# A change to a kernel

A Trainium2 kernel in Tile for eight cores. Each change is traced through the code before it is run; then its result is given, and at the end why.

## The inputs

From the reference program:

~~~python
D_MODEL = 2048
BATCH = 1
SEQ = 256
DEPTH = 1
N_META = 16
MIX_WIDTH = D_MODEL
POOL_WIDTH = MIX_WIDTH // 2
CONV_WIDTH = MIX_WIDTH - POOL_WIDTH
POOL_WINDOWS = (2, 4, 8, 16)
N_POOL_GROUPS = len(POOL_WINDOWS)
POOL_GROUP_DIM = POOL_WIDTH // N_POOL_GROUPS
CONV_HEADS = 8
CONV_KSIZE = 31
IN_WIDTH = POOL_WIDTH + 2 * CONV_WIDTH
PEER_HEADS = 8
PEER_NKEYS = 128
PEER_EXPERTS = PEER_NKEYS * PEER_NKEYS
PEER_QDIM = 256
PEER_HALF = PEER_QDIM // 2
PEER_TOPK = 16
PEER_ROWS = 16
RMS_EPS = 1e-6
LN_EPS = 1e-5
kernel_name = "hymba_pool_conformer_peer_block"
_drawn_inputs = setup_float32
def setup_float32(seed: int = 0) -> dict:
    key = jax.random.key(0)
    ks = jax.random.split(key, 20)
    f32 = jnp.float32
    D, L = D_MODEL, DEPTH
    def nrm(k, shape, scale):
        return jax.random.normal(k, shape, f32) * scale
    return {
        "x": nrm(ks[0], (BATCH, SEQ, D), 1.0),
        "meta_tokens": nrm(ks[1], (N_META, D), 1.0),
        "mix_norm_g": 1.0 + nrm(ks[2], (L, D), 0.02),
        "w_in": nrm(ks[3], (L, D, IN_WIDTH), D ** -0.5),
        "pool_w": nrm(ks[4], (L, N_POOL_GROUPS, POOL_GROUP_DIM, POOL_GROUP_DIM), POOL_GROUP_DIM ** -0.5),
        "pool_scale": 1.0 + nrm(ks[5], (L, POOL_WIDTH), 0.02),
        "conv_dw_w": nrm(ks[6], (L, CONV_KSIZE, CONV_WIDTH), CONV_KSIZE ** -0.5),
        "conv_dw_b": nrm(ks[7], (L, CONV_WIDTH), 0.02),
        "conv_ln_g": 1.0 + nrm(ks[8], (L, CONV_WIDTH), 0.02),
        "conv_ln_b": nrm(ks[9], (L, CONV_WIDTH), 0.02),
        "conv_pw_w": nrm(ks[10], (L, CONV_WIDTH, CONV_WIDTH), CONV_WIDTH ** -0.5),
        "conv_pw_b": nrm(ks[11], (L, CONV_WIDTH), 0.02),
        "w_out": nrm(ks[12], (L, MIX_WIDTH, D), MIX_WIDTH ** -0.5),
        "ffn_norm_g": 1.0 + nrm(ks[13], (L, D), 0.02),
        "peer_wq": nrm(ks[14], (L, D, PEER_HEADS * PEER_QDIM), D ** -0.5),
        "peer_keys": nrm(ks[15], (L, PEER_HEADS, 2, PEER_NKEYS, PEER_HALF), PEER_HALF ** -0.5),
        "peer_down": nrm(ks[16], (L, PEER_EXPERTS, D), D ** -0.5),
        "peer_up": nrm(ks[17], (L, PEER_EXPERTS, D), 0.5),
        "final_norm_g": 1.0 + nrm(ks[18], (D,), 0.02),
    }
def setup_float32(seed=0):
    import zlib
    import numpy as np
    out = dict(_drawn_inputs(seed))
    spreads = {}
    factors = {}
    for name, (base, spread) in spreads.items():
        noise = np.random.default_rng([zlib.crc32(name.encode()), seed]).standard_normal(out[name].shape)
        drawn = base * np.exp(spread * noise) if base else spread * noise
        out[name] = __import__('jax').numpy.asarray(drawn.astype(out[name].dtype))
    for name, factor in factors.items():
        out[name] = (out[name] * factor).astype(out[name].dtype)
    return out
def setup_inputs():
    return {k: jnp.asarray(v).astype(jnp.bfloat16) for k, v in setup_float32(0).items()}
~~~

## The kernel

This version passes the check below. Parts that the changes do not touch are left out, as marked.

~~~python
from contextlib import ExitStack
from concourse import mybir
import concourse.bass as bass
BF = mybir.dt.bfloat16
F32 = mybir.dt.float32
U32 = mybir.dt.uint32
ALU = mybir.AluOpType
AF = mybir.ActivationFunctionType
AX = mybir.AxisListType
X8 = ("core_a", "core_b", "hbm")
RG = [list(range(8))]
P = 128
D = 2048
T = 256
NM = 16
TT = T + NM
RMS_EPS = 1e-6
LN_EPS = 1e-5
NEG = -3.0e38
DEPTH = 3
RING = 6
WQ_AT = (8, 9, 10, 11)
def input_shard_spec():
    return {
        "conv_dw_w": (None, None, X8),
        "conv_dw_b": (None, X8),
        "pool_scale": (None, X8),
        "conv_pw_w": (None, None, X8),
        "conv_pw_b": (None, X8),
        "w_out": (None, None, X8),
        "ffn_norm_g": (None, X8),
        "final_norm_g": (X8,),
        "peer_wq": (None, None, X8),
        "peer_keys": (None, X8, None, None, None),
        "peer_down": (None, X8, None),
        "peer_up": (None, X8, None),
    }
def kernel(tc, ins, outs):
# ... lines 39 to 43 left out
    SYNC = mybir.DependencyInfo(mybir.DependencyClass.Sync, mybir.DependencyReason.DATA)
    chain = []
    class Ordered:
        def __init__(self, eng):
            self.eng = eng
        def __getattr__(self, op):
            f = getattr(self.eng, op)
            def call(*args, **kw):
                return tc.keep_in_program_order(f(*args, **kw))
            return call
    pe, dve, act_, pool, sp = (Ordered(e) for e in (nc.tensor, nc.vector, nc.scalar, nc.gpsimd, nc.sync))
    act_.preload_act_table(AF.Silu)
    def load(dst, src, paced=True):
        i = sp.dma_start(out=dst, in_=src)
        if paced:
            if len(chain) >= DEPTH:
                tc.add_manual_dep(i.ins, chain[-DEPTH].ins.name, SYNC, reason="pace loads")
            chain.append(i)
        return i
    with tc.sbuf_pool(name="persist", bufs=1) as pp:
        def T1(shape, dt, name):
            return pp.tile(shape, dt, name=name)
# ... lines 66 to 73 left out
        V16 = lambda t: t[:].bitcast(BF)
        dT = T1([P, 8, 2048], F32, "dT")
        dTv = dT[:].rearrange("p k e -> p (k e)").bitcast(BF).rearrange("p (k e two) -> p k e two", k=8, two=2)
        gel = [T1([P, 2048], BF, f"gel{a}") for a in range(2)]
        act = [T1([P, 16, P], BF, f"act{a}") for a in range(2)]
        wq = T1([P, 16, 256], BF, "wq")
        keysT = T1([P, 2, P], F32, "keysT")
        h2t = T1([P, 2, 256], F32, "h2t")
        gfin = T1([P, 256], F32, "gfin")
        rs3 = T1([P, 2], F32, "rs3")
        ident = T1([P, P], BF, "ident")
        identf = T1([P, P], F32, "identf")
        onesf = T1([P, P], F32, "onesf")
        onesb = T1([P, 1], BF, "onesb")
# ... lines 88 to 90 left out
        def rsqrt(ap, n):
            pool.tensor_tensor(ap, ap, mhalf[:, 0:n], ALU.pow)
        with tc.collective(replica_groups=RG, sems=16,
                           shared_outs=[t[:] for t in f1 + b1 + f3 + bk]) as cc, ExitStack() as ctx:
            sems = list(cc.sems)
            sent = {}
            def gather(dst, src, k):
                sent[k] = dst, cc.remote_dma_broadcast_einops(dst, src, remote_sem=sems[k], repeat="R p f -> S p R f")
            def scatter(dst, src, k):
                sent[k] = dst, cc.remote_dma_broadcast_einops(dst, src, remote_sem=sems[k],
                                                              rearrange="R p S f -> S p R f")
            def arrive(k):
                dst, n = sent[k]
                cc.wait_inc(sems[k], n, acquire=[dst])
            ptp = ctx.enter_context(tc.psum_pool(name="ptp", bufs=2))
            with tc.psum_pool(name="pfl", bufs=2) as pfl, tc.psum_pool(name="pmm", bufs=4) as pmm:
                ring = []
                wqsrc = ins["peer_wq"][0].rearrange("(r p two) c -> p r (two c)", p=P, two=2)
                dnt = pp.tile([P, RING, 512], F32, name="dnt")
                evac = [0]
                late_loads = []
                def next_piece():
                    n = len(ring)
                    if n == 32:
                        return
                    if n in WQ_AT:
                        q = WQ_AT.index(n)
                        load(wq[:, 4 * q:4 * q + 4].rearrange("p (r two) c -> p r (two c)", two=2),
                             wqsrc[:, 2 * q:2 * q + 2])
                    i, b = n // 2, n % 2
                    load(dnt[:, n % RING, :].bitcast(BF), ins["peer_down"][0, i * P:(i + 1) * P, b * 1024:(b + 1) * 1024])
                    ring.append(n)
                def fill(cnt, engines="DA", defer=False):
                    todo = []
                    for _ in range(cnt):
                        n = evac[0]
                        if n == 32:
                            break
                        evac[0] += 1
                        i, b = n // 2, n % 2
                        t = pfl.tile([P, 512], F32, name="tf")
                        for k in range(4):
                            pe.transpose(t[:, k * P:(k + 1) * P], dnt[:, n % RING, k * P:(k + 1) * P], identf[:])
                        todo.append((t[:].rearrange("p (k e) -> p k e", k=4),
                                     dT[:, b * 4:(b + 1) * 4, i * P:(i + 1) * P], engines[n % len(engines)]))
                        if not defer:
                            drain(todo)
                    return todo
                def drain(todo):
                    while todo:
                        src, dst, eng = todo.pop(0)
                        if eng == "A":
                            act_.copy(dst, src)
                        else:
                            dve.tensor_copy(dst, src)
                        next_piece()
                        if late_loads:
                            late_loads[0](2 if len(ring) < 32 else 4)
                def MM():
                    return pmm.tile([P, 512], F32, name="mm")
                def TP():
                    return ptp.tile([P, 1024], BF, name="tp")
                hg = lambda a, k: V16(f3[a])[:, k // 2, (k % 2) * P:(k % 2 + 1) * P]
                def scores(a):
                    arrive(4 + a)
                    st3 = T1([P, 1], F32, f"st3{a}")
                    dve.tensor_reduce(st3[:], f3[a][:, :, 128:129].rearrange("p r s -> p s r"), AX.X, ALU.add)
                    dve.tensor_scalar(rs3[:, a:a + 1], st3[:], 1.0 / D, RMS_EPS, ALU.mult, ALU.add)
                    rsqrt(rs3[:, a:a + 1], 1)
                    qT = pp.tile([P, 2, P], F32, name="qT")
                    pq = MM()
                    for q in range(2):
                        for k in range(16):
                            pe.matmul(pq[:, q * P:(q + 1) * P], wq[:, k, q * P:(q + 1) * P], hg(a, k),
                                             start=(k == 0), stop=(k == 15))
                    act_.copy(qT[:], pq[:, 0:256].rearrange("p (a b) -> p a b", a=2))
                    s = T1([P, 2, P], F32, f"s{a}")
                    ps = MM()
                    for q in range(2):
                        pe.matmul(ps[:, q * P:(q + 1) * P], qT[:, q, :], keysT[:, q, :], start=True, stop=True)
                    act_.activation(s[:], ps[:, 0:256].rearrange("p (q n) -> p q n", q=2), AF.Copy,
                                         scale=rs3[:, a:a + 1])
                    return s
                def top16(vals, idx, src, tmp):
                    dve.max(out=vals[:, 0:8], in_=src)
                    dve.match_replace(tmp, vals[:, 0:8], src, NEG)
                    dve.max(out=vals[:, 8:16], in_=tmp)
                    dve.max_index(idx[:, 0:8], vals[:, 0:8], src)
                    dve.max_index(idx[:, 8:16], vals[:, 8:16], tmp)
                pack = [T1([P, 3, 16], BF, f"pack{a}") for a in range(2)]
# ... lines 181 to 183 left out
                def lists(a, s):
                    s2 = work[:].rearrange("p (q n) -> p q n", q=2)
                    for q in range(2):
                        top16(v[a][:, q], vi[a][:, q], s[:, q], s2[:, q])
                def route(a):
                    tv = T1([P, 16], F32, f"tv{a}")
                    pos = T1([P, 16], U32, f"pos{a}")
                    cand = pp.tile([P, 256], F32, name="cand")
                    cand2 = work
                    dve.tensor_tensor(cand[:].rearrange("p (i j) -> p i j", i=16),
                                      v[a][:, 0, :].unsqueeze(2).to_broadcast([P, 16, 16]),
                                      v[a][:, 1, :].unsqueeze(1).to_broadcast([P, 16, 16]), ALU.add)
                    top16(tv[:], pos[:], cand[:], cand2[:])
                    nm = T1([P, 1], F32, f"nm{a}")
                    dve.tensor_scalar(nm[:], tv[:, 0:1], -0.5, None, ALU.mult)
                    ex = T1([P, 16], F32, f"ex{a}")
                    act_.activation(ex[:], tv[:], AF.Tanh, scale=0.5, bias=nm[:])
                    den = T1([P, 16], F32, f"den{a}")
                    sm = T1([P, 1], F32, f"sm{a}")
                    vif = T1([P, 2, 16], BF, f"vif{a}")
                    ji = T1([P, 2, 16], U32, f"ji{a}")
                    jf = T1([P, 2, 16], BF, f"jf{a}")
                    eq = work[:].bitcast(BF).rearrange("p (q i j) -> p q i j", q=2, i=16)
                    dve.tensor_copy(vif[:], vi[a][:])
                    dve.tensor_scalar(ji[:, 0, :], pos[:], 4, None, ALU.logical_shift_right)
                    dve.tensor_scalar(ji[:, 1, :], pos[:], 15, None, ALU.bitwise_and)
                    dve.tensor_copy(jf[:], ji[:])
                    for q in range(2):
                        dve.tensor_tensor(eq[:, q], jf[:, q].unsqueeze(2).to_broadcast([P, 16, 16]),
                                          iota[:, 0:16].unsqueeze(1).to_broadcast([P, 16, 16]), ALU.is_equal)
                        dve.tensor_tensor(eq[:, q], eq[:, q],
                                          vif[:, q].unsqueeze(1).to_broadcast([P, 16, 16]), ALU.mult)
                        with nc.allow_low_precision("indices below 128 are exact"):
                            dve.tensor_reduce(pack[a][:, q, :], eq[:, q], AX.X, ALU.add)
                    dve.tensor_scalar(den[:], ex[:], -1.0, 1.0, ALU.mult, ALU.add)
                    dve.reciprocal(den[:], den[:])
                    dve.scalar_tensor_tensor(ex[:], ex[:], 1.0, den[:], ALU.add, ALU.mult, accum_out=sm[:])
                    dve.reciprocal(sm[:], sm[:])
                    dve.tensor_scalar(pack[a][:, 2, :], ex[:], sm[:], None, ALU.mult)
                def send_routes(a):
                    t = TP()
                    pe.transpose(t[0:48, 0:P], pack[a][:].rearrange("p v k -> p (v k)"), ident[:])
                    dve.tensor_copy(pk[a][:], t[0:48, 0:P])
                    n = 0
                    for w in range(3):
                        n += cc.remote_dma_broadcast_einops(bk[a][:, w, :], pk[a][w * 16:(w + 1) * 16, :],
                                                            remote_sem=sems[6 + a], repeat="R k t -> S (R k) t")
                    sent[6 + a] = bk[a][:], n
                GSs = wq[:].rearrange("p (a s h) t -> p a s (h t)", a=2, s=8)
                def gates_mine(a):
                    arrive(6 + a)
                    mine = T1([P, 3, 16], F32, f"mine{a}")
                    dve.tensor_copy(mine[:], bk[a][:, :, bass.ds(pid * 16, 16)])
                    return mine
                def gates(a, mine, t4):
                    GSv = GSs[:, a].rearrange("p s (i t) -> p s i t", t=16)
                    A = pp.tile([P, 4, P], BF, name="A")
                    B = pp.tile([P, 4, P], BF, name="B")
                    pg = MM()
                    for u in range(4):
                        tt = t4 * 4 + u
                        dve.tensor_scalar(A[:, u, :], iota[:], mine[:, 0, tt:tt + 1], mine[:, 2, tt:tt + 1],
                                          ALU.is_equal, ALU.mult)
                        (dve if u < 2 else pool).tensor_scalar(B[:, u, :], iota[:], mine[:, 1, tt:tt + 1], None,
                                                              ALU.is_equal)
                        pe.matmul(pg[:, u * P:(u + 1) * P], B[:, u, :], A[:, u, :], start=True, stop=True)
                    act_.copy(GSv[:, :, :, t4 * 4:(t4 + 1) * 4].rearrange("p s i u -> p u s i"),
                              pg[:].rearrange("p (u s i) -> p u s i", u=4, s=8))
                def send_gates(a):
                    scatter(V16(f1[a])[:, :, 0:256], GSs[:, a], 8 + a)
                def hidden(a, j, part=None):
                    if part != 1:
                        hidden.ph = MM()
                    ph = hidden.ph
                    for k in range(0 if part != 1 else 8, 16 if part != 0 else 8):
                        pe.matmul(ph[:], hg(a, k), dTv[:, k // 2, j * 512:(j + 1) * 512, k % 2], start=(k == 0), stop=(k == 15))
                    if part != 0:
                        act_.activation(gel[a][:, j * 512:(j + 1) * 512], ph[:], AF.Gelu, scale=rs3[:, a:a + 1])
                def gated(a):
                    arrive(8 + a)
                    G = V16(f1[a])[:, :, 0:256].rearrange("p r (i t) -> p i r t", t=16)
# ... lines 265 to 271 left out
                                act[a][:, b * 8 + h * 4:b * 8 + h * 4 + 4].rearrange("p i (r t) -> p i r t", t=16),
                                t[:, h * 512:(h + 1) * 512].rearrange("p (i r t) -> p i r t", i=4, t=16),
                                G[:, b * 8 + h * 4:b * 8 + h * 4 + 4], ALU.mult)
                with tc.sbuf_pool(name="early", bufs=1) as ep:
                    def E1(shape, dt, name):
                        return ep.tile(shape, dt, name=name)
                    junk = E1([P, 256], BF, "junk")
                    dve.memset(junk[:], 0.0)
                    def warm(n):
                        t = MM()
                        for _ in range(n):
                            pe.matmul(t[:, 0:256], junk[:, 0:P], junk[:], start=True, stop=True)
                    warm(15)
                    spare = lambda k: dT[:, k, 1024:2048].bitcast(BF)
                    xt = [spare(a) for a in range(2)]
                    mt = wq[0:NM, 0:8, :].rearrange("p a b -> p (a b)")
                    mt2 = E1([P, 256], BF, "mt2")
                    win = [spare(2 + j).rearrange("p (k c) -> p k c", k=16) for j in range(3)]
                    vr1 = E1([48, P], BF, "vr1")
                    vr2 = E1([22, P], BF, "vr2")
                    vcol = E1([P, 72], F32, "vcol")
                    wsrc = ins["w_in"][0].rearrange("(k p) c -> p k c", p=P)
                    rows = lambda ap, n: ap.rearrange("(a b) -> a b", a=n) if len(ap.shape) == 1 else ap
                    act_.dma_start(out=vr1[0:16, :], in_=rows(ins["mix_norm_g"][0], 16))
                    load(xt[0], ins["x"][0, 0:P, :], False)
                    act_.dma_start(out=vr1[16:47, :], in_=ins["conv_dw_w"][0])
                    act_.dma_start(out=vr1[47:48, :], in_=rows(ins["conv_dw_b"][0], 1))
                    load(mt2[:], ins["meta_tokens"][:, :].flatten().rearrange("(p f) -> p f", p=P), False)
                    load(mt, ins["meta_tokens"][:, :], False)
                    load(win[1], wsrc[:, :, bass.ds(pid * P + 1024, P)], False)
                    load(win[2], wsrc[:, :, bass.ds(pid * P + 2048, P)], False)
                    load(win[0], wsrc[:, :, bass.ds(pid * P, P)], False)
                    load(xt[1], ins["x"][0, P:T, :], False)
                    def small_loads():
                        for r0, n, ap in ((0, 8, ins["conv_ln_g"][0]), (8, 8, ins["conv_ln_b"][0]),
                                          (16, 1, ins["pool_scale"][0]), (17, 1, ins["conv_pw_b"][0]),
                                          (18, 2, ins["ffn_norm_g"][0].rearrange("(p two) -> two p", two=2)), (20, 2, ins["final_norm_g"][:])):
                            pool.dma_start(out=vr2[r0:r0 + n, :], in_=rows(ap, n))
                    pwl = E1([P, 2, P], BF, "pwl")
                    pww = E1([P, 8, P], BF, "pww")
                    xo = E1([P, 2, 256], BF, "xo")
                    wo = E1([P, 16, 256], BF, "wo")
                    keyt = E1([P, 2, P], BF, "keyt")
                    load(pww[:], ins["conv_pw_w"][0].rearrange("(k p) c -> p k c", p=P))
                    load(pwl[:], ins["pool_w"][0, bass.ds(grp, 1), :, bass.ds(half * P, P)]
                         .rearrange("o (j p) c -> p (o j) c", p=P))
                    load(xo[:], ins["x"][0].rearrange("(a p) d -> p a d", p=P)[:, :, bass.ds(pid * 256, 256)])
                    load(keyt[:], ins["peer_keys"][0, 0].rearrange("q n d -> n q d"))
                    wosrc = ins["w_out"][0].rearrange("(k p) c -> p k c", p=P)
                    pool.memset(onesf[:], 1.0)
                    pool.affine_select(out=identf[:], in_=onesf[:], compare_op=ALU.is_equal, fill=0.0, base=0,
                                            pattern=[[-1, P]], channel_multiplier=1)
                    pool.tensor_copy(ident[:], identf[:])
                    pool.memset(onesb[:], 1.0)
                    pool.iota(iota[:], pattern=[[1, P]], base=0, channel_multiplier=0,
                                   allow_small_or_imprecise_dtypes=True)
                    sel8 = E1([P, NM], F32, "sel8")
                    pool.memset(sel8[:], 1.0)
                    pool.affine_select(out=sel8[:], in_=sel8[:], compare_op=ALU.is_ge, fill=0.0, base=0,
                                            pattern=[[-8, NM]], channel_multiplier=1)
                    pool.affine_select(out=sel8[:], in_=sel8[:], compare_op=ALU.is_ge, fill=0.0, base=7,
# ... lines 333 to 341 left out
                    V = lambda c: vcol[:, c:c + 1]
# ... lines 343 to 349 left out
                    def stats(a):
                        if a == 0:
                            act_.activation(gel[1][:, 0:256], mt2[:], AF.Square, accum_out=ssq[:, 2:3])
                            act_.activation(gel[0][:, 0:D], xt[0], AF.Square, accum_out=ssq[:, 0:1])
                            pm_ = MM()
                            pe.matmul(pm_[0:NM, 0:1], sel8[:], ssq[:, 2:3], start=True, stop=True)
                            dve.tensor_scalar(rc[0:NM, 2:3], pm_[0:NM, 0:1], 1.0 / D, RMS_EPS, ALU.mult, ALU.add)
                            dve.tensor_scalar(rc[:, 0:1], ssq[:, 0:1], 1.0 / D, RMS_EPS, ALU.mult, ALU.add)
                            pool.tensor_tensor(rc[:, 0:3:2], rc[:, 0:3:2], mhalf[:, 0:2], ALU.pow)
                        else:
                            act_.activation(gel[0][:, 0:D], xt[1], AF.Square, accum_out=ssq[:, 1:2])
                            dve.tensor_scalar(rc[:, 1:2], ssq[:, 1:2], 1.0 / D, RMS_EPS, ALU.mult, ALU.add)
                            rsqrt(rc[:, 1:2], 1)
                    def spread(a):
                        if a == 0:
                            dve.tensor_scalar(dg[0:NM, 0:NM], identf[0:NM, 0:NM], rc[0:NM, 2:3], None, ALU.mult)
                        c0, c1 = (0, NM + P) if a == 0 else (NM + P, TT)
                        dve.tensor_scalar(dg[:, c1 - P:c1], identf[:], rc[:, a:a + 1], None, ALU.mult)
                        prs = MM()
                        pe.matmul(prs[:, 0:c1 - c0], onesf[:], dg[:, c0:c1], start=True, stop=True)
                        dve.tensor_copy(rstd[:, c0:c1], prs[:, 0:c1 - c0])
                    def transposes(a, between=None):
                        gain = lambda k0, kn, w: vcol[:, k0:k0 + kn].unsqueeze(2).to_broadcast([P, kn, w])
                        for b in range(2):
                            t = TP()
                            for k in range(8):
                                pe.transpose(t[:, k * P:(k + 1) * P], xt[a][:, (b * 8 + k) * P:(b * 8 + k + 1) * P], ident[:])
                            if between:
                                between()
                                between = None
                            if b == 0:
                                dve.tensor_tensor(xT[:, 0:8, NM + a * P:NM + (a + 1) * P],
                                                  t[:].rearrange("p (k t) -> p k t", k=8), gain(0, 8, P), ALU.mult)
                                continue
                            for k in range(8):
                                dst, src = xT[:, 8 + k, NM + a * P:NM + (a + 1) * P], t[:, k * P:(k + 1) * P]
                                if k < 6:
                                    act_.activation(dst, src, AF.Copy, scale=V(8 + k))
                                else:
                                    dve.tensor_scalar(dst, src, V(8 + k), None, ALU.mult)
                        if a == 0:
                            t = TP()
                            for k in range(16):
                                pe.transpose(t[:, k * NM:(k + 1) * NM], mt[:, k * P:(k + 1) * P], ident[0:NM, 0:NM])
                            dve.tensor_tensor(xT[:, :, 0:NM], t[:, 0:16 * NM].rearrange("p (k t) -> p k t", k=16),
                                              gain(0, 16, NM), ALU.mult)
                    for _ in range(RING):
                        next_piece()
                    for q in range(4):
                        load(wo[:, 4 * q:4 * q + 4], wosrc[:, 4 * q:4 * q + 4])
                    diag = E1([P, 31, P], BF, "diag")
                    def taps(eng, k0, k1):
                        for k in range(k0, k1):
                            eng.tensor_scalar(diag[:, k, :], ident[:], V(16 + k), 0.5, ALU.mult, ALU.mult)
                    taps(pool, 0, 14)
                    taps(dve, 14, 18)
                    transposes(0)
                    stats(0)
                    taps(dve, 18, 25)
                    spread(0)
                    small_loads()
                    taps(dve, 25, 31)
                    xgn = E1([P, TT], F32, "xgn")
                    xan = E1([P, TT], F32, "xan")
                    th = E1([P, TT], F32, "th")
                    glu = E1([P, 30 + TT], BF, "glu")
                    xp = E1([P, TT], F32, "xp")
                    S = E1([P, 4, TT], F32, "S")
                    sq = E1([P, T], BF, "sq")
                    pool.memset(glu[:, 0:30], 0.0)
                    def span(a):
                        return (0, NM + P) if a == 0 else (NM + P, TT)
                    def proj(a, j):
                        c0, c1 = span(a)
                        pj = MM()
                        for k in range(16):
                            pe.matmul(pj[:, 0:c1 - c0], win[j][:, k, :], xT[:, k, c0:c1], start=(k == 0), stop=(k == 15))
                        return pj[:, 0:c1 - c0]
                    def gated_unit(a, pa, pg):
                        c0, c1 = span(a)
                        dve.tensor_tensor(xgn[:, c0:c1], pg, rstd[:, c0:c1], ALU.mult)
                        act_.activation(th[:, c0:c1], xgn[:, c0:c1], AF.Tanh, scale=0.5)
                        dve.tensor_tensor(xan[:, c0:c1], pa, rstd[:, c0:c1], ALU.mult)
                        dve.scalar_tensor_tensor(glu[:, 30 + c0:30 + c1], th[:, c0:c1], 1.0, xan[:, c0:c1],
                                                 ALU.add, ALU.mult)
                    def pooled(a, pp_):
                        c0, c1 = span(a)
                        t0 = NM + a * P
                        dve.tensor_tensor(xp[:, c0:c1], pp_, rstd[:, c0:c1], ALU.mult)
                        sh, lo = 1, 0
                        for w in range(4):
                            src = xp[:] if w == 0 else S[:, w - 1, :]
                            lo += sh
                            b0 = max(lo, c0)
                            dve.tensor_tensor(S[:, w, b0:c1], src[:, b0:c1], src[:, b0 - sh:c1 - sh], ALU.add)
                            sh *= 2
                        dve.scalar_tensor_tensor(
                            V16(p1[a])[:, P:2 * P], S[:, bass.ds(grp, 1), t0:t0 + P].rearrange("p o t -> p (o t)"),
                            isel[:], xp[:, t0:t0 + P], ALU.mult, ALU.subtract)
                    def conv(a):
                        t0 = NM + a * P
                        pcv = MM()
                        for k in range(31):
                            pe.matmul(pcv[:, 0:P], diag[:, k, :], glu[:, t0 + k:t0 + k + P],
                                      start=(k == 0), stop=(k == 30))
                        return pcv
                    def send_conv_begin(a, pcv):
                        pv = V16(p1[a])
                        act_.activation(pv[:, 0:P], pcv[:, 0:P], AF.Identity, bias=V(47))
                        act_.activation(sq[:, a * P:(a + 1) * P], pcv[:, 0:P], AF.Square, bias=V(47))
                        def end():
                            pst = MM()
                            pe.matmul(pst[:, 0:1], pv[:, 0:P], onesb[:], start=True, stop=True)
                            pe.matmul(pst[:, 1:2], sq[:, a * P:(a + 1) * P], onesb[:], start=True, stop=True)
                            dve.tensor_copy(p1[a][:, 128:130], pst[:, 0:2])
                            gather(f1[a][:], p1[a][:], a)
                        return end
                    xres = E1([P, 2, T], BF, "xres")
                    def own_vectors():
                        tps = TP()
                        pe.transpose(tps[:, 0:22], vr2[:], ident[0:22, 0:22])
                        dve.tensor_copy(vcol[:, 48:70], tps[:, 0:22])
                        t = TP()
                        for q in range(2):
                            pe.transpose(t[:, q * P:(q + 1) * P], keyt[:, q, :], ident[:])
                        act_.copy(keysT[:], t[:, 0:256].rearrange("p (a b) -> p a b", a=2))
                        t = TP()
                        for dt in range(2):
                            for a in range(2):
                                pe.transpose(t[:, (dt * 2 + a) * P:(dt * 2 + a + 1) * P],
                                                    xo[:, a, dt:256:2], ident[:])
                        dve.tensor_copy(xres[:], t[:, 0:512].rearrange("p (a b) -> p a b", a=2))
                    def mix_stats(a):
                        arrive(a)
                        st = E1([P, 2], F32, f"st{a}")
                        dve.tensor_reduce(st[:], f1[a][:, :, 128:130].rearrange("p r s -> p s r"), AX.X, ALU.add)
                        mu = E1([P, 2], F32, f"mu{a}")
                        m2 = E1([P, 1], F32, f"m2{a}")
                        dve.tensor_scalar(mu[:], st[:], 1.0 / 1024, None, ALU.mult)
                        dve.scalar_tensor_tensor(m2[:], mu[:, 0:1], mu[:, 0:1], mu[:, 1:2], ALU.mult, ALU.subtract)
                        dve.tensor_scalar(mu[:, 1:2], m2[:], -1.0, LN_EPS, ALU.mult, ALU.add)
                        rsqrt(mu[:, 1:2], 1)
                        dg2 = E1([P, 2, P], F32, f"dg2{a}")
                        poolg = E1([P, 2, P], BF, f"poolg{a}")
                        dve.tensor_scalar(dg2[:, 0, :], identf[:], mu[:, 0:1], None, ALU.mult)
                        dve.tensor_copy(poolg[:], V16(f1[a])[:, bass.ds(grp * 2, 2), P:2 * P])
                        dve.tensor_scalar(dg2[:, 1, :], identf[:], mu[:, 1:2], None, ALU.mult)
                        return poolg, dg2
                    def mix_bcast(a, st):
                        poolg, dg2 = st
                        pbc = MM()
                        pe.matmul(pbc[:, 0:256], onesf[:], dg2[:].rearrange("p a b -> p (a b)"), start=True, stop=True)
                        return poolg, pbc
                    def mix_pool(a, st):
                        pya = MM()
                        for j in range(2):
                            pe.matmul(pya[:, 0:P], pwl[:, j, :], st[0][:, j, :], start=(j == 0), stop=(j == 1))
                        act_.activation(p2[a][:, 0:P], pya[:, 0:P], AF.Copy, scale=V(64))
                    def mix_norm(a, st, q):
                        fb = V16(f1[a])
                        lnb = st[1][:, 0:256].rearrange("p (a b) -> p a b", a=2)
                        z = act[a][:].rearrange("p a b -> p (a b)").bitcast(F32).rearrange("p (r t) -> p r t", r=8)
                        cvn = gel[a][:, 0:1024].rearrange("p (r t) -> p r t", r=8)
                        r = slice(4 * q, 4 * q + 4)
                        dve.tensor_tensor(z[:, r], fb[:, r, 0:P], lnb[:, 0:1, :].to_broadcast([P, 4, P]), ALU.subtract)
                        dve.tensor_tensor(z[:, r], z[:, r], lnb[:, 1:2, :].to_broadcast([P, 4, P]), ALU.mult)
                        for rr in range(4 * q, 4 * q + 4):
                            act_.activation(cvn[:, rr], z[:, rr], AF.Silu, scale=V(48 + rr), bias=V(56 + rr))
                        return cvn
                    def mix_out(a, cvn):
                        pyb = MM()
                        for k in range(8):
                            pe.matmul(pyb[:, 0:P], pww[:, k, :], cvn[:, k, :], start=(k == 0), stop=(k == 7))
                        dve.tensor_scalar(p2[a][:, P:2 * P], pyb[:, 0:P], V(65), None, ALU.add)
                        gather(b1[a][:], p2[a][:], 2 + a)
                    xa0 = proj(0, 1)
                    xg0 = proj(0, 2)
                    gated_unit(0, xa0, xg0)
                    xp0 = proj(0, 0)
                    pcv0 = conv(0)
                    pooled(0, xp0)
                    stats(1)
                    spread(1)
                    transposes(1, send_conv_begin(0, pcv0))
                    h2own = E1([P, 2, T], F32, "h2own")
                    sqh = E1([P, 2, T], BF, "sqh")
                    def project(a):
                        arrive(2 + a)
                        cs = slice(a * P, (a + 1) * P)
                        pv = V16(p3[a])
                        ph = MM()
                        for dt in range(2):
                            pe.matmul(ph[:, dt * P:(dt + 1) * P], ident[:], xres[:, dt, cs], start=True, stop=False)
                            for k in range(16):
                                rhs = b1[a][:, k, 0:P] if k < 8 else b1[a][:, k - 8, P:2 * P]
                                pe.matmul(ph[:, dt * P:(dt + 1) * P], wo[:, k, dt:256:2], rhs, start=False, stop=(k == 15))
                        h2 = ph[:, 0:256].rearrange("p (a b) -> p a b", a=2)
                        act_.activation(sqh[:, :, cs], h2, AF.Square)
                        for dt in range(2):
                            dve.tensor_scalar(pv[:, dt * P:(dt + 1) * P], h2[:, dt], V(66 + dt), None, ALU.mult)
                        pst = MM()
                        for dt in range(2):
                            pe.matmul(pst[:, 0:1], sqh[:, dt, cs], onesb[:], start=(dt == 0), stop=(dt == 1))
                        dve.tensor_copy(p3[a][:, 128:129], pst[:, 0:1])
                        gather(f3[a][:], p3[a][:, 0:129], 4 + a)
                        return h2
                    def residual(a, h2):
                        cs = slice(a * P, (a + 1) * P)
                        act_.copy(h2own[:, :, cs], h2)
                        pr = MM()
                        for dt in range(2):
                            pe.transpose(pr[:, dt * P:(dt + 1) * P], h2own[:, dt, cs], identf[:])
                        act_.copy(h2t[:, a, :].rearrange("p (c two) -> p two c", two=2),
                                  pr[:, 0:256].rearrange("p (two c) -> p two c", two=2))
                    own_vectors()
                    xa1 = proj(1, 1)
                    xg1 = proj(1, 2)
                    mix0 = mix_stats(0)
                    gated_unit(1, xa1, xg1)
                    mix0 = mix_bcast(0, mix0)
                    xp1 = proj(1, 0)
                    pcv1 = conv(1)
                    cvn0 = mix_norm(0, mix0, 0)
                    end1 = send_conv_begin(1, pcv1)
                    mix_norm(0, mix0, 1)
                    pooled(1, xp1)
                    end1()
                    mix_pool(0, mix0)
                    todo = fill(2, "DA", True)
                    mix_out(0, cvn0)
                    drain(todo)
                    todo = fill(2, "DA")
                    mix1 = mix_stats(1)
                    h20 = project(0)
                    mix1 = mix_bcast(1, mix1)
                    cvn1 = mix_norm(1, mix1, 0)
                    mix_norm(1, mix1, 1)
                    residual(0, h20)
                    mix_pool(1, mix1)
                    todo = fill(2, "DA", True)
                    mix_out(1, cvn1)
                    drain(todo)
                    act_.preload_act_table(AF.Gelu)
                    fill(4, "DA")
                    dg9 = E1([P, 2, P], F32, "dg9")
                    for dt in range(2):
                        dve.tensor_scalar(dg9[:, dt, :], identf[:], V(68 + dt), None, ALU.mult)
                    pg9 = MM()
                    pe.matmul(pg9[:, 0:256], onesf[:], dg9[:].rearrange("p a b -> p (a b)"), start=True, stop=True)
                    act_.copy(gfin[:], pg9[:, 0:256])
                    fill(4, "DA")
                    s0 = scores(0)
                    lists(0, s0)
                    hidden(0, 0)
                    h21 = project(1)
                    residual(1, h21)
                    route(0)
                    fill(4, "A")
                    hidden(0, 1, 0)
                    send_routes(0)
                    hidden(0, 1, 1)
                    s1 = scores(1)
                with tc.sbuf_pool(name="late", bufs=1, reuse_waits="tile") as lp:
                    def L1(shape, dt, name):
                        return lp.tile(shape, dt, name=name)
                    ups = [L1([P, D], BF, f"up{i}") for i in range(16)]
                    up_pieces = iter([(i, b) for i in range(16) for b in range(2)])
                    def load_ups(n):
                        for _ in range(n):
                            i, b = next(up_pieces, (None, None))
                            if i is not None:
                                load(ups[i][:, b * 1024:(b + 1) * 1024],
                                     ins["peer_up"][0, i * P:(i + 1) * P, b * 1024:(b + 1) * 1024])
                    late_loads.append(load_ups)
                    load_ups(6)
                    lists(1, s1)
                    hidden(1, 0)
                    mine0 = gates_mine(0)
                    gates(0, mine0, 0)
                    fill(2, "A")
                    gates(0, mine0, 1)
                    fill(1, "A")
                    hidden(1, 1, 0)
                    gates(0, mine0, 2)
                    hidden(1, 1, 1)
                    gates(0, mine0, 3)
                    send_gates(0)
                    route(1)
                    fill(4, "A")
                    hidden(0, 2)
                    send_routes(1)
                    hidden(1, 2)
                    fill(3, "A")
                    mine1 = gates_mine(1)
                    gates(1, mine1, 0)
                    fill(2, "A")
                    gates(1, mine1, 1)
                    fill(32, "A")
                    hidden(0, 3, 0)
                    gates(1, mine1, 2)
                    hidden(0, 3, 1)
                    gates(1, mine1, 3)
                    send_gates(1)
                    hidden(1, 3)
                    gated(0)
                    fin = [act[a][:].rearrange("p i t -> p (i t)") for a in range(2)]
            with tc.psum_pool(name="pup", bufs=6, reuse_waits="tile") as pu:
                acc = [[pu.tile([P, 512], F32, name="u", tag="u") for c in range(4)] for a in range(2)]
                def up(a, i0=0, i1=16):
                    for i in range(i0, i1):
                        for c in range(4):
                            pe.matmul(acc[a][c][:], act[a][:, i, :], ups[i][:, c * 512:(c + 1) * 512],
                                      start=(i == 0), stop=(i == 15))
                def partials(a):
                    RS = gel[a][:].rearrange("p (s d) -> p s d", s=8)
                    for c in range(4):
                        if c % 2:
                            act_.copy(gel[a][:, c * 512:(c + 1) * 512], acc[a][c][:])
                        else:
                            dve.tensor_copy(gel[a][:, c * 512:(c + 1) * 512], acc[a][c][:])
                    scatter(b1[a][:], RS, 10 + a)
                def combine(a):
                    arrive(10 + a)
                    psm = pu.tile([P, 512], F32, name="u", tag="u")
                    for r in range(8):
                        pe.matmul(psm[:, 0:256], ident[:], b1[a][:, r, :], start=(r == 0), stop=(r == 7))
                    dve.tensor_tensor(h2t[:, a, :], psm[:, 0:256], h2t[:, a, :], ALU.add)
                    act_.activation(gel[a][:, 0:256], h2t[:, a, :], AF.Square, accum_out=p3[a][:, 128:129])
                    dve.tensor_tensor(V16(p3[a])[:, 0:256], h2t[:, a, :], gfin[:], ALU.mult)
                    gather(f3[a][:], p3[a][:, 0:129], 12 + a)
                def finish(a):
                    arrive(12 + a)
                    st9 = pp.tile([P, 1], F32, name=f"st9{a}")
# ... lines 683 to 705 left out
~~~

## The check

Each version is built for the chip and then run in the instruction-level simulator with its race detector on. The run must end, and the outputs must be finite and agree with the reference within bounds. A version can fail by a data race, a semaphore race, a deadlock, NaN or inf, wrong values, a read of memory that it has not written, or a refusal by the build. The simulator fills memory that was never written with NaN and refuses most reads of bytes that still belong to an earlier tile. Tile gives a tile its slot at its first write; tiles of one tag take their slots in the order in which the code first writes them, while other ready work may be reordered; a deadlock over slots is found when the kernel is built. The race detector takes semaphore waits and drains, with what follows from them, as order. Queue order serves between TensorE's matmuls and transposes, except in the row-tile case below; on another engine it does not order a compute instruction's write after an earlier compute instruction's read, whatever the distance. It also counts as data races, when nothing orders them, two engines on one PSUM bank and 32-partition quadrant, reads included; two matmuls from different row tiles of one tiling mode into one bank and quadrant; and two Pool instructions in which different Q7 cores both read or both write the same 16 partitions, the cores being counted from each operand's start partition. A wait on an engine's compute instruction covers its earlier compute instructions. Most reads of SBUF or PSUM bytes last written under another tensor's name are refused, padding included.

## Change 1, to the kernel above

~~~diff
--- before.py
+++ after.py
@@ -19,7 +19,7 @@
 NEG = -3.0e38
 DEPTH = 3
 RING = 6
-WQ_AT = (8, 9, 10, 11)
+WQ_AT = (7, 8, 9, 10)
 def input_shard_spec():
     return {
         "conv_dw_w": (None, None, X8),
@@ -109,6 +109,11 @@
                 dnt = pp.tile([P, RING, 512], F32, name="dnt")
                 evac = [0]
                 late_loads = []
+                first = []
+                def slot(n):
+                    return first[0][:, n % RING, :] if n < RING or 2 * RING <= n < 3 * RING else dnt[:, n % RING, :]
+                def before(n):
+                    return n - 2 * RING if n < 4 * RING else n - RING
                 def next_piece():
                     n = len(ring)
                     if n == 32:
@@ -118,7 +123,7 @@
                         load(wq[:, 4 * q:4 * q + 4].rearrange("p (r two) c -> p r (two c)", two=2),
                              wqsrc[:, 2 * q:2 * q + 2])
                     i, b = n // 2, n % 2
-                    load(dnt[:, n % RING, :].bitcast(BF), ins["peer_down"][0, i * P:(i + 1) * P, b * 1024:(b + 1) * 1024])
+                    load(slot(n).bitcast(BF), ins["peer_down"][0, i * P:(i + 1) * P, b * 1024:(b + 1) * 1024])
                     ring.append(n)
                 def fill(cnt, engines="DA", defer=False):
                     todo = []
@@ -130,20 +135,21 @@
                         i, b = n // 2, n % 2
                         t = pfl.tile([P, 512], F32, name="tf")
                         for k in range(4):
-                            pe.transpose(t[:, k * P:(k + 1) * P], dnt[:, n % RING, k * P:(k + 1) * P], identf[:])
-                        todo.append((t[:].rearrange("p (k e) -> p k e", k=4),
+                            pe.transpose(t[:, k * P:(k + 1) * P], slot(n)[:, k * P:(k + 1) * P], identf[:])
+                        todo.append((n, t[:].rearrange("p (k e) -> p k e", k=4),
                                      dT[:, b * 4:(b + 1) * 4, i * P:(i + 1) * P], engines[n % len(engines)]))
                         if not defer:
                             drain(todo)
                     return todo
                 def drain(todo):
                     while todo:
-                        src, dst, eng = todo.pop(0)
+                        n, src, dst, eng = todo.pop(0)
                         if eng == "A":
                             act_.copy(dst, src)
                         else:
                             dve.tensor_copy(dst, src)
-                        next_piece()
+                        while len(ring) < 32 and before(len(ring)) <= n:
+                            next_piece()
                         if late_loads:
                             late_loads[0](2 if len(ring) < 32 else 4)
                 def MM():
@@ -284,7 +290,7 @@
                     warm(15)
                     spare = lambda k: dT[:, k, 1024:2048].bitcast(BF)
                     xt = [spare(a) for a in range(2)]
-                    mt = wq[0:NM, 0:8, :].rearrange("p a b -> p (a b)")
+                    mt = dT[0:NM, 5, 1024:2048].bitcast(BF)
                     mt2 = E1([P, 256], BF, "mt2")
                     win = [spare(2 + j).rearrange("p (k c) -> p k c", k=16) for j in range(3)]
                     vr1 = E1([48, P], BF, "vr1")
@@ -393,10 +399,12 @@
                                 pe.transpose(t[:, k * NM:(k + 1) * NM], mt[:, k * P:(k + 1) * P], ident[0:NM, 0:NM])
                             dve.tensor_tensor(xT[:, :, 0:NM], t[:, 0:16 * NM].rearrange("p (k t) -> p k t", k=16),
                                               gain(0, 16, NM), ALU.mult)
-                    for _ in range(RING):
+                    first.append(E1([P, RING, 512], F32, "first"))
+                    for n in range(2 * RING):
                         next_piece()
-                    for q in range(4):
-                        load(wo[:, 4 * q:4 * q + 4], wosrc[:, 4 * q:4 * q + 4])
+                        if n == 3:
+                            for q in range(4):
+                                load(wo[:, 4 * q:4 * q + 4], wosrc[:, 4 * q:4 * q + 4])
                     diag = E1([P, 31, P], BF, "diag")
                     def taps(eng, k0, k1):
                         for k in range(k0, k1):
@@ -405,10 +413,7 @@
                     taps(dve, 14, 18)
                     transposes(0)
                     stats(0)
-                    taps(dve, 18, 25)
-                    spread(0)
-                    small_loads()
-                    taps(dve, 25, 31)
+                    taps(dve, 18, 21)
                     xgn = E1([P, TT], F32, "xgn")
                     xan = E1([P, TT], F32, "xan")
                     th = E1([P, TT], F32, "th")
@@ -523,14 +528,25 @@
                         dve.tensor_scalar(p2[a][:, P:2 * P], pyb[:, 0:P], V(65), None, ALU.add)
                         gather(b1[a][:], p2[a][:], 2 + a)
                     xa0 = proj(0, 1)
+                    warm(5)
+                    spread(0)
+                    taps(dve, 21, 31)
+                    small_loads()
                     xg0 = proj(0, 2)
+                    warm(4)
                     gated_unit(0, xa0, xg0)
                     xp0 = proj(0, 0)
+                    transposes(1)
                     pcv0 = conv(0)
                     pooled(0, xp0)
+                    send_conv_begin(0, pcv0)()
+                    xa1 = proj(1, 1)
+                    xg1 = proj(1, 2)
+                    xp1 = proj(1, 0)
                     stats(1)
+                    own_vectors()
                     spread(1)
-                    transposes(1, send_conv_begin(0, pcv0))
+                    todo = fill(2, "A", True)
                     h2own = E1([P, 2, T], F32, "h2own")
                     sqh = E1([P, 2, T], BF, "sqh")
                     def project(a):
@@ -561,54 +577,49 @@
                             pe.transpose(pr[:, dt * P:(dt + 1) * P], h2own[:, dt, cs], identf[:])
                         act_.copy(h2t[:, a, :].rearrange("p (c two) -> p two c", two=2),
                                   pr[:, 0:256].rearrange("p (two c) -> p two c", two=2))
-                    own_vectors()
-                    xa1 = proj(1, 1)
-                    xg1 = proj(1, 2)
+                    gated_unit(1, xa1, xg1)
+                    drain(todo)
                     mix0 = mix_stats(0)
-                    gated_unit(1, xa1, xg1)
+                    pcv1 = conv(1)
                     mix0 = mix_bcast(0, mix0)
-                    xp1 = proj(1, 0)
-                    pcv1 = conv(1)
                     cvn0 = mix_norm(0, mix0, 0)
                     end1 = send_conv_begin(1, pcv1)
                     mix_norm(0, mix0, 1)
                     pooled(1, xp1)
                     end1()
                     mix_pool(0, mix0)
-                    todo = fill(2, "DA", True)
+                    todo = fill(2, "D", True)
                     mix_out(0, cvn0)
                     drain(todo)
-                    todo = fill(2, "DA")
+                    fill(2, "A")
                     mix1 = mix_stats(1)
-                    h20 = project(0)
                     mix1 = mix_bcast(1, mix1)
                     cvn1 = mix_norm(1, mix1, 0)
                     mix_norm(1, mix1, 1)
+                    mix_pool(1, mix1)
+                    h20 = project(0)
+                    todo = fill(2, "D", True)
+                    mix_out(1, cvn1)
+                    act_.preload_act_table(AF.Gelu)
+                    drain(todo)
                     residual(0, h20)
-                    mix_pool(1, mix1)
-                    todo = fill(2, "DA", True)
-                    mix_out(1, cvn1)
-                    drain(todo)
-                    act_.preload_act_table(AF.Gelu)
-                    fill(4, "DA")
                     dg9 = E1([P, 2, P], F32, "dg9")
                     for dt in range(2):
                         dve.tensor_scalar(dg9[:, dt, :], identf[:], V(68 + dt), None, ALU.mult)
                     pg9 = MM()
                     pe.matmul(pg9[:, 0:256], onesf[:], dg9[:].rearrange("p a b -> p (a b)"), start=True, stop=True)
                     act_.copy(gfin[:], pg9[:, 0:256])
-                    fill(4, "DA")
+                    fill(2, "D")
                     s0 = scores(0)
                     lists(0, s0)
+                    route(0)
                     hidden(0, 0)
+                    fill(5, "A")
                     h21 = project(1)
                     residual(1, h21)
-                    route(0)
+                    hidden(0, 1)
+                    send_routes(0)
                     fill(4, "A")
-                    hidden(0, 1, 0)
-                    send_routes(0)
-                    hidden(0, 1, 1)
-                    s1 = scores(1)
                 with tc.sbuf_pool(name="late", bufs=1, reuse_waits="tile") as lp:
                     def L1(shape, dt, name):
                         return lp.tile(shape, dt, name=name)
@@ -621,7 +632,8 @@
                                 load(ups[i][:, b * 1024:(b + 1) * 1024],
                                      ins["peer_up"][0, i * P:(i + 1) * P, b * 1024:(b + 1) * 1024])
                     late_loads.append(load_ups)
-                    load_ups(6)
+                    load_ups(4)
+                    s1 = scores(1)
                     lists(1, s1)
                     hidden(1, 0)
                     mine0 = gates_mine(0)
~~~

### Trace

1. Diff by hunk.
 - `WQ_AT` becomes (7, 8, 9, 10): the four wq loads come with those pieces.
 - `slot(n)`, `before(n)`: pieces 0-5 and 12-17 go to a new tile `first`, the others to `dnt`.
 - `next_piece` and `fill` use `slot(n)`; `drain` carries n and loads while `before(len(ring)) <= n`.
 - `mt` moves from wq to `dT[0:NM, 5, 1024:2048]`.
 - `first` [P, 6, 512] F32 in the early pool, twelve pieces up front, wo loads after piece 3.
 - `taps(dve, ...)`, `spread(0)`, `small_loads`, `warm`, `transposes(1)`, the projections and `own_vectors` are reordered (pmm, pfl and ptp tags).
 - The fills of the early part get new counts and engines; `route(0)`, `hidden(0, 1)`, `send_routes(0)` move.
 - `load_ups(4)` replaces 6, and `scores(1)` moves behind it.

2. Ring. Up front n = 0..11: 0-5 fill `first` slots 0-5, 6-11 fill `dnt` slots 0-5. Drain of n = 0: `before(12)` = 0, so piece 12 goes to `first` slot 0, whose old content was piece 0, already transposed. Drain of 6: `before(18)` = 6, and piece 18 goes to `dnt` slot 0, last held by 6. After 11, ring is 24; `before(24)` = 18, so drains 12-17 load nothing. Drain of 18 loads 24 into slot 0, last held by 18. Drain of 25 loads 31; then ring is 32. No piece overwrites one not yet transposed, and each load precedes its transposes in program order, where Tile adds the waits.

3. wq and `mt`. wq loads now come at n = 7..10, early. Does anything still use wq as scratch there? `mt` was the printed user and has moved. The new `mt` is 16 partitions by 1024 F32, viewed as 2048 BF; `load(mt, ...)` writes it under the name dT and the `pe.transpose(t[:, k * NM:(k + 1) * NM], mt[...` calls read it. `spare` covers k = 0..4 only, so k = 5 does not overlap it. dT columns 1024 and up are written by `fill` for i >= 8, n >= 16, far later than the reads. Sound.

4. Space. `first` adds 12288 bytes. The early tiles that can be sized (wo 8 KiB, diag 7.75 KiB, S 4.25 KiB and smaller) come to roughly 50 KiB with the unseen xT, so about 62 KiB; the late pool holds sixteen 4 KiB ups, 64 KiB, after early closes. The exact early total cannot be formed from the print, but growth alone does not show a refusal.

5. Life of `first`. Its last piece is 17. Are all its reads inside the early pool? The fills before that pool closes are 2, 2, 2, 2, 2, 5, 4 = 19, so n = 0..18 are transposed there. Pieces 19..31 use dnt. The late fills 2, 1, 4, 3, 2 and `fill(32, "A")` take the remaining 13.

6. pmm, four slots. xa0, warm, prs, xg0 take four; the second warm and xp0 need released ones, and the warm tiles have no reader while prs is freed by `dve.tensor_copy(rstd[...`. Later xa1, xg1, xp1 stay open with spread(1)'s prs as the fourth; `gated_unit(1, xa1, xg1)` frees two before `conv(1)`. The deferred `fill(2, "A", True)` holds both pfl tiles, and `drain(todo)` comes before the next fill. No cycle over slots appears.

7. Moved operands. `spread(0)` reads rc from `stats(0)`, which stays earlier; `gated_unit(0)` reads rstd after it. `conv(0)` reads diag after `taps(dve, 21, 31)`; taps 14-21 and Pool's 0-14 come earlier. `own_vectors` reads vr2 after `small_loads()`, and V(64), V(65), V(48+) are read after it. `scores(1)` reads wq before `gates(0, ...)` overwrites it through GSs, and `project(1)` has sent its data by then.

8. `hidden`. Column block j needs dT `[:, k // 2, j * 512:(j + 1) * 512]` for all eight k//2. `fill` of piece n writes `dT[:, b * 4:(b + 1) * 4, i * P:(i + 1) * P]` with i = n // 2, b = n % 2. So j = 0 needs i = 0..3, pieces 0..7, and j = 1 needs i = 4..7, pieces 8..15: sixteen drained pieces.
 Is the count reached at each call? Old code: 2+2+2+4+4 = 14 before `hidden(0, 0)`, then `fill(4, "A")` = 18 before `hidden(0, 1, 0)`. Enough.
 New code, in order:
 - `todo = fill(2, "A", True)` after spread(1): 2
 - `todo = fill(2, "D", True)` before mix_out(0): 4
 - `fill(2, "A")`: 6
 - `todo = fill(2, "D", True)` before mix_out(1): 8
 - `fill(2, "D")` before scores(0): 10
 - `hidden(0, 0)`: needs 8, has 10.
 - `fill(5, "A")`: 15, that is n = 0..14.
 - `hidden(0, 1)`: needs 16, has 15.
 Piece 15 (i = 7, b = 1) is written to dT[:, 4:8, 896:1024] only by the `fill(4, "A")` that follows `send_routes(0)`.

9. Does something else write those bytes earlier? `spare` and `mt` lie in columns 1024:2048. Fills with other n touch other i or the other half of k. The omitted lines of the early section come before the twelve piece loads, so no piece fill can stand there. The read: for k = 8..15 the matmul takes `dTv[:, k // 2, 512:1024, k % 2]`, which includes columns 896..1023 of k//2 = 4..7. dT is a persist tile with one buffer, so nothing has written these bytes under that name.
 Could reordering save it? Tile takes dependencies from the access history in trace order; the later write of piece 15 is a write after that read and must wait for it. So the read comes first on every schedule.

10. Remaining calls. `hidden(1, 0)` needs 8, has 19. `hidden(1, 1, 0)` in late has 22. `hidden(0, 2)` needs pieces 16..23: 19+2+1+4 = 26. `hidden(0, 3, 0)` runs after `fill(32, "A")`. Only `hidden(0, 1)` is short.

11. Weighing. Ring order, `mt`, pool lives and PSUM slots close. The one fault is certain: `hidden(0, 1)` feeds TensorE 128 columns by four k blocks of dT that have never been written. In the simulator those bytes are NaN, and they would go on through the Gelu into gel[0]; the fault met first is the read itself. The forecast is a failure as a read of memory never written, with NaN as the other form in which it could be reported.

Verdict before the run: it reads memory that it has not written, or goes out of bounds (chance of passing: 3 in 100).

### Result

The version read memory that it had not written, or went out of bounds.

~~~text
concourse.bass_interp.WorkerFailure: Worker process crashed during simulation: 1 (exit code 1), 2 (exit code 1), 3 (exit code 1), 4 (exit code 1), 5 (exit code 1), 6 (exit code 1), 7 (exit code 1), 8 (exit code 1)
Worker 1 raised RuntimeError: Attempt to read data for sbuf tensor dT_119 (id: 20) accessed memory that's partially uninitialized
(The other workers' errors are in this exception's `raised`, and on stderr.)
~~~

## Trying a fix

Step 8 found it: the partly uninitialized `dT_119` is `dT`, read by `hidden(0, 1)` with 15 of 16 pieces filled. `fill(5, "A")` set the short count. The repair must supply piece 15 first; raising that count keeps the new order. The other `hidden` calls have enough.

~~~diff
--- before.py
+++ after.py
@@ -615,5 +615,5 @@
                     route(0)
                     hidden(0, 0)
-                    fill(5, "A")
+                    fill(6, "A")
                     h21 = project(1)
                     residual(1, h21)
~~~

Ten pieces plus six cover n = 0..15, so `dT[:, 4:8, 896:1024]` is written before its read. The early total becomes 20, and twelve pieces remain for the late pool. Its drains still call for 4 + 5 * 2 + 7 * 4 = 42 halves against 32. Drain 19 loads piece 25 over transposed piece 19. No slot is added; a race hidden behind the stopped run is the remaining risk. Chance of passing: 88 in 100.

The patched version passed the check.

The run confirms that sixteen pieces before `hidden(0, 1)` suffice in the simulator; the patched version was not run on a chip. The patch cures the fault: piece 15 is now written before it is read. Its transposes and `act_.copy` now come before `project(1)` in the code. The later fills each start one piece further on: `fill(4, "A")` takes pieces 16..19, and `fill(32, "A")` has one piece fewer to take. Of the 42 halves counted above, 4 come from `load_ups(4)` itself and 38 from the drains. The other hunks passed together, so none is proven alone.

## Why change 1 failed

The deciding rule comes from the code and the message: most reads, this matmul's among them, must follow the write of all their bytes, and Tile orders a read only after writes that precede it in the code. Before the change, 14 pieces preceded `hidden(0, 0)`, and `fill(4, "A")` gave 18 before `hidden(0, 1, 0)`, so piece 15 was in place. A chip would be harmed (not run): TensorE would multiply leftover bytes, and `gel[0]` would be wrong.

The trace in hindsight. Step 8 decided it, and step 9 closed the ways out: an earlier write under dT and a reordering. The first of these rests partly on left-out lines, of which none is shown to write dT. Step 4's "roughly 50 KiB" rests on the unseen xT and stayed an estimate. The result settles the form of the failure left open in step 11: the read itself was refused. The patched version's pass also supports the closings on space, `first`, `mt` and the slots. The deciding steps 8 and 9 hold.

To carry over. When the counts of a piecewise `fill` are redistributed around its consumers, add up the drained pieces before each consumer and compare with the highest piece index its column block reads plus one, since pieces count from 0; one short leaves a corner of the block unwritten.
